# A change to a kernel

A Trainium2 kernel in raw Bass. Each change is traced through the code before it is run; then its result is given, and at the end why.

## The inputs

From the reference program:

~~~python
D_MODEL = 2048
BATCH = 1
SEQ = 256
DEPTH = 1
DEC_BATCH = 8
DEC_SEQ = 1
PAST_LEN = 2048
PAGE_SIZE = 128
HEAD_DIM = 128
H_DN = 8
H_MOBA = 8
W_DN = H_DN * HEAD_DIM
W_MOBA = H_MOBA * HEAD_DIM
W_MIX = W_DN + W_MOBA
CONV_W = 4
CONV_CH = 3 * W_DN
DN_CHUNK = 64
MOBA_BLOCK = 256
MOBA_TOPK = 3
MOBA_Q_CHUNK = 16
N_BUCKETS = 32
MAX_DISTANCE = 128
N_MEM = 256
H_X = 4
W_X = H_X * HEAD_DIM
D_FF = -(-(8 * D_MODEL) // (3 * 256)) * 256
ALPHA = (2 * DEPTH) ** 0.25
BETA_INIT = (8 * DEPTH) ** -0.25
LN_EPS = 1e-5
RMS_EPS = 1e-6
L2_EPS = 1e-6
OFF_ZA = 3 * W_DN
OFF_BA = 4 * W_DN
OFF_AA = OFF_BA + H_DN
OFF_QB = OFF_AA + H_DN
OFF_KB = OFF_QB + W_MOBA
OFF_VB = OFF_KB + W_MOBA
W_IN_COLS = OFF_VB + W_MOBA
kernel_name = 'hybrid_gdn_moba_decoder_step'
~~~

The reference program's inputs, by name, type and shape:

~~~text
x_prompt: float32 [1, 256, 2048]
x_sample: float32 [8, 1, 2048]
cache_k: float32 [1, 160, 128, 8, 128]
cache_v: float32 [1, 160, 128, 8, 128]
cache_mem_k: float32 [1, 8, 256, 4, 128]
cache_mem_v: float32 [1, 8, 256, 4, 128]
state_dn: float32 [1, 8, 8, 128, 128]
state_conv: float32 [1, 8, 3, 3072]
page_table: int32 [8, 16]
mem_prompt: float32 [1, 256, 2048]
w_in: float32 [1, 2048, 7184]
dn_conv_w: float32 [1, 4, 3072]
dn_a_log: float32 [1, 8]
dn_dt_bias: float32 [1, 8]
dn_norm_w: float32 [1, 128]
w_out: float32 [1, 2048, 2048]
rel_bias: float32 [32, 8]
x_wq: float32 [1, 2048, 512]
x_wkv: float32 [1, 2048, 1024]
x_wo: float32 [1, 512, 2048]
ffn_w1: float32 [1, 2048, 11264]
ffn_w2: float32 [1, 5632, 2048]
ln_g: float32 [1, 3, 2048]
ln_b: float32 [1, 3, 2048]
~~~

## The kernel

This version passes the check below. Parts that the changes do not touch are left out, as marked.

~~~python
from contextlib import ExitStack
import math
import numpy as np
import concourse.bass as bass
from concourse import mybir
F32 = mybir.dt.float32
F32R = mybir.dt.float32r
I32 = mybir.dt.int32
U32 = mybir.dt.uint32
ACT = mybir.ActivationFunctionType
ALU = mybir.AluOpType
AXX = mybir.AxisListType.X
ds = bass.ds
P = 128
D_MODEL = 2048
KC = D_MODEL // P
SEQ = 256
NSAMP = 8
T = SEQ + NSAMP
H = 8
HX = 4
N_MEM = 256
PAST = 2048
PAGE = 128
PAGES = PAST // PAGE
BLOCKS = PAST // 256
TOPK = 3
D_FF = 5632
CONV_W = 4
W_IN_COLS = 7184
ALPHA = 2.0 ** 0.25
SCALE = P ** -0.5
# ... lines 33 to 37 left out
_C = {}
# ... lines 39 to 42 left out
    _C[_name] = (_at, _width)
    _at += _width
C_COLS = _at
# ... lines 46 to 75 left out
class Steps:
    def __init__(self, sem, names, start=0):
        self.sem, self.start = sem, start
# ... lines 79 to 83 left out
    def begin(self, i):
        return i * self.n + self.start
def wait(eng, steps, name, i=0):
    eng.wait_ge(steps.sem, steps.at(name, i))
def build(nc, a, o):
    ctx = ExitStack()
    with ctx:
        def sb(name, shape, dt=F32, stack=ctx):
            return stack.enter_context(nc.sbuf_tensor(name, shape, dt))
        def sem(name):
            return ctx.enter_context(nc.semaphore(name))
        def steps(name, names, start=0):
            return Steps(sem(name), names, start)
        x_scratch = nc.dram_tensor("x_scratch", (2, P, KC, T), F32).ap()
        gr_scratch = nc.dram_tensor("gr_scratch", (H, OHW), F32).ap()
        pid_scratch = nc.dram_tensor("pid_scratch", (64, 8), I32).ap()
        C = sb("C", [P, C_COLS])
# ... lines 101 to 115 left out
        pj = sb("pj", [P, 32, T], stack=mix)
        qb = sb("qb", [P, H, T], stack=mix)
        kv = sb("kv", [P, 2 * H, T], stack=mix)
        conv_w = sb("conv_w", [P, CONV_W, 24], stack=mix)
        sconv = sb("sconv", [P, 24, NSAMP], stack=mix)
        edge = sb("edge", [P, 24, 3 + NSAMP], stack=mix)
# ... lines 122 to 131 left out
        scores = sb("scores", [P, PAGES, 64], stack=mix)
        pt = sb("pt", [P, 2 * TOPK, 64], stack=mix)
        pown = sb("pown", [P, NSAMP, H], stack=mix)
        smp = sb("smp", [P, 24, NSAMP], stack=mix)
        so = sb("so", [P, H, NSAMP], stack=mix)
# ... lines 137 to 144 left out
        pj_flat = pj[:].rearrange("p a n -> p (a n)")
# ... lines 146 to 170 left out
        kring = sb("kring", [P, 4, H, P], stack=sA)
        qrow = sb("qrow", [P, H, P], stack=sA)
        qdiag = sb("qdiag", [P, H, P], stack=sA)
        srow = sb("srow", [P, PAGES, H], stack=sA)
        ct = sb("ct", [P, 3, T], stack=sA)
        cs = sb("cs", [P, 2, T], stack=sA)
        rs = sb("rs", [P, 2, T], stack=sA)
        cwi = sb("cwi", [P, CONV_W, 3], stack=sA)
# ... lines 179 to 211 left out
        sC = ExitStack()
        att_q, att_k, att_v = (sb(n, [P, 2, SEQ], stack=sC) for n in ("att_q", "att_k", "att_v"))
        slope = sb("slope", [P, 2, SEQ], stack=sC)
        att_p = sb("att_p", [P, 2, SEQ], stack=sC)
        att_pt = sb("att_pt", [P, 3, P], stack=sC)
        vk_rows = sb("vk_rows", [P, 2, 4, P], stack=sC)
        astat = sb("astat", [P, 3, 2], stack=sC)
# ... lines 219 to 227 stand in the diff
        mean, rstd = sb("mean", [P, T]), sb("rstd", [P, T])
        sX = ExitStack()
        xq = sb("xq", [P, HX, T], stack=sX)
# ... lines 231 to 233 left out
        spare = C[:, _C["levels"][0]:]
# ... lines 235 to 258 left out
        psum_g = ctx.enter_context(nc.psum_tensor("psum_g", [P, 2, 512], F32))
        M = ctx.enter_context(nc.psum_tensor("M", [P, 6, 512], F32))
# ... lines 261 to 263 left out
        hi_done, raw_used, mm_done, psum_free = (sem(n) for n in ("hi_done", "raw_used", "mm_done", "psum_free"))
        out_done = sem("out_done")
        gr_done = sem("gr_done")
        conv_kept = sem("conv_kept")
        s_out = sem("s_out")
        s_pe = steps("s_pe", [f"t{g}" for g in range(16)] + ["rows", "ab", "abt", "cum", "gr"])
        s_act = steps("s_act", [f"hi{g}" for g in range(16)] + [
            "xs", "abh", "cw", "ln", "sc", "sc2", "abt", "beta", "exp", "ln1", "ea", "ngc", "eg", "dtot", "kdec",
            "sdec", "sbeta", "beta2", "gr", "brow"])
        s_dve = steps("s_dve", [f"lo{g}" for g in range(16)] + [
            "xs", "abl", "ab", "y", "mn", "sp", "g", "gsp", "bsp", "tot", "bdec",
            "cv0", "cv1", "cv1a", "cv2", "cv2a"])
# ... lines 276 to 286 stand in the diff
        d_ptab, d_pid = sem("d_ptab"), sem("d_pid")
        lv = range(LEVELS)
        b_pe = steps("b_pe", ["gcb", "kk", "kt", "vt", "qk"] + [f"{n}{l}" for l in lv for n in ("t1_", "xt_", "yt_")
                              if (n, l) != ("xt_", LEVELS - 1)] + ["kc", "u0", "s1", "u1", "s2", "o", "rms"])
        b_act = steps("b_act", ["q2", "v2", "egb", "dec", "kcn", "u0", "s1", "u1", "sq", "oc", "log", "rsq"])
        b_dve = steps("b_dve", ["da", "qd", "at0", "qkd", "vb", "rk", "kd"] + [f"{n}{l}" for l in lv for n in (
            "t1_", "x_", "y_") if (n, l) != ("x_", LEVELS - 1)] + ["sdec", "sf", "ow", "oz"], start=1)
        b_pool = steps("b_pool", ["tg", "k2", "x", "y"] + [f"cm{l}" for l in lv])
        e_pe = steps("e_pe", ["mem", "small", "rows", "own", "pt", "pown"])
        e_act = steps("e_act", ["mem", "small", "smp", "logits", "exp", "pt"])
        e_dve = steps("e_dve", ["pack", "prod", "last"] + [f"c{n}" for n in range(BLOCKS)] +
                      ["own", "max", "rsum", "norm", "diag", "pown"])
        e_out = sem("e_out")
        c_pe = steps("c_pe", ["sk", "tv", "sc", "ub", "pv", "tp", "so", "oo"], start=1)
        c_act = steps("c_act", ["ks", "qs", "vs", "tv", "e0", "e1", "tp"])
# ... lines 302 to 308 stand in the diff
        f_act = steps("f_act", ["sq", "log", "rsq", "hi0", "hi1"])
        f_dve = steps("f_dve", ["ow", "oz", "lo0", "lo1"])
        k_full = [sem(f"k_full{s}") for s in range(4)]
        k_used = sem("k_used")
# ... lines 313 to 315 left out
        l_pe = steps("l_pe", ["sum", "var"])
        l_act = steps("l_act", ["mean"] + [f"s{g}" for g in q4] + ["log", "rstd"] + [f"{n}{g}" for g in q4 for n in "ah"])
        l_dve = steps("l_dve", [f"c{g}" for g in q4] + [f"n{g}" for g in q4] + [f"lo{g}" for g in q4])
        xk_full, xv_full = sem("xk_full"), sem("xv_full")
        x_pool = steps("x_pool", [f"qd{b}" for b in range(NSAMP)])
# ... lines 321 to 330 left out
        STAGES = {}
# ... lines 332 to 337 left out
        def load_unit(sp, turn, u, src, nk=KC):
            sp.wait_ge(raw_used, turn * 4 + (u + 1))
            sp.dma_start(raw[:, u % 2, 0:nk], src).then_inc(raw_full[u % 2], 16)
        def upper(act, turn, u, nk=KC):
# ... lines 342 to 344 left out
        def lower(dve, turn, u, nk=KC):
# ... lines 346 to 348 left out
        def upper_next(act, turn, u, nk=KC):
            upper(act, turn, u + 1, nk) if u < 3 else upper(act, turn + 1, 0, nk)
        def lower_next(dve, turn, u, nk=KC):
            lower(dve, turn, u + 1, nk) if u < 3 else lower(dve, turn + 1, 0, nk)
# ... lines 353 to 359 left out
        def unit(pe, turn, u, x_hi, x_lo, width=T, nk=KC):
            pe.wait_ge(raw_used, turn * 4 + (u + 3))
            pe.wait_ge(psum_free, turn * 4 + (u + 1))
            products(pe, psum_g[:, u % 2, 0:width], u % 2, lambda w, s, k: w[:, s, k],
                     x_hi, x_lo, nk).then_inc(mm_done, 1)
        def unit_done(eng, turn, u):
            eng.wait_ge(mm_done, turn * 4 + (u + 3))
        def unit_slots(pe, turn, u, between):
            pe.wait_ge(raw_used, turn * 4 + (u + 3))
            pe.wait_ge(psum_free, turn * 4 + (u + 1))
# ... lines 370 to 381 left out
        XH, XL = (lambda k: xh[:, k]), (lambda k: xl[:, k])
        def settle(eng):
            eng.wait_ge(d_const, 16)
        E_OUT = 16 * 7
        GROUPS = [("w1a", "w2a", 0, 16), ("w1b", "w2b", 16, 16), ("w1c", "w2c", 32, 12)]
        FF = D_FF // P
        END = STAGES["w2c"][0] + STAGES["w2c"][1]
# ... lines 389 to 394 stand in the diff
            mem = a["mem_prompt"][0].rearrange("(t p) d -> p t d", p=P)
            xp = a["x_prompt"][0].rearrange("(t p) d -> p t d", p=P)
# ... lines 397 to 403 left out
            with sp.Fori(0, n) as i:
# ... lines 405 to 415 left out
            with sp.Fori(0, n) as i:
# ... lines 417 to 422 left out
            wait(sp, b_dve, "oz", 3)
            wait(sp, e_act, "smp")
            wait(sp, e_dve, "pown")
            sp.wait_ge(e_out, E_OUT)
            sp.wait_ge(gr_done, 16)
# ... lines 428 to 448 stand in the diff
            for u in (2, 3):
                load_unit(sp, turn_out, u, w_out[:, :, u * P:(u + 1) * P])
            with sp.Fori(1, n_out) as i:
                for u in range(4):
                    load_unit(sp, i + turn_out, u, w_out[:, :, ds((i * 4 + u) * P, P)])
            turn, _ = STAGES["xq"]
# ... lines 455 to 457 left out
            turn, _ = STAGES["xo"]
# ... lines 459 to 484 left out
        def _(pool):
            pool.sem_inc(turn_stored, 2)
# ... lines 487 to 495 left out
            pool.dma_start(x_scratch[1], xl[:].bitcast(F32)).then_inc(d_xs, 16)
            turn, n = STAGES["a"]
# ... lines 498 to 531 stand in the diff
                                        .unsqueeze(2).to_broadcast([P, 4, P]), ALU.mult).then_inc(b_pool.sem, 1)
                wait(pool, b_pool, "tg", i)
                settle(pool)
                nc.gpsimd.tensor_copy(k2[:].rearrange("p (h c) n -> p h (c n)", c=2),
                                      pj[:, ds(i * 2 + 8, 2), 0:SEQ]).then_inc(b_pool.sem, 1)
# ... lines 537 to 540 left out
                wait(pool, b_dve, "at0", i)
                for l in lv:
# ... lines 543 to 545 left out
                    mask = C[:, _C["levels"][0] + l * P:_C["levels"][0] + (l + 1) * P]
                    nc.gpsimd.tensor_tensor(cm[l % 2][:], at0[:], over(mask), ALU.mult).then_inc(b_pool.sem, 1)
                wait(pool, b_pool, f"cm{LEVELS - 1}", i)
# ... lines 549 to 556 stand in the diff
                                       vk_rows[:, par, n:n + 2]).then_inc(rows_out[par], 16)
                    wait(pool, c_dve, "st", 2 * i + par)
                    pool.dma_start(o["dn_sample"][0, ds(i * 2 + par, 1)].rearrange("a h d e -> d (a h) e"),
                                   state[:, par]).then_inc(state_out[par], 16)
                    pool.wait_ge(rows_out[par], i * 32 + 32)
                    pool.wait_ge(state_out[par], i * 16 + 16)
                    pool.sem_inc(turn_stored, 1)
            mix_room_free(pool)
            for b in range(NSAMP):
                for src, dst, full in ((a["cache_mem_k"], xk_rows, xk_full), (a["cache_mem_v"], xv_rows, xv_full)):
                    pool.dma_start(dst[:, b], src[0, b].rearrange("(t p) h d -> p t h d", p=P)).then_inc(full, 16)
            pool.wait_ge(psum_free, 4 * STAGES["xo"][0] + 2)
# ... lines 569 to 575 left out
        def _(act):
            act.sem_inc(psum_free, 2)
            act.sem_inc(a_act.sem, 1)
# ... lines 579 to 586 left out
            for src, dst in sync:
                act.dma_start(dst, src).then_inc(d_rows, 16)
# ... lines 589 to 593 left out
            for g in range(16):
                wait(act, s_pe, f"t{g}")
                dst = mem_h if g < 8 else xh
# ... lines 597 to 609 left out
            with act.Fori(0, n) as i:
                for u in range(4):
# ... lines 612 to 614 left out
                    nc.scalar.copy(mem_kv[:, ds(i * 4 + u, 1)].rearrange("p a n -> p (a n)"),
                                   psum_g[:, u % 2, 0:N_MEM]).then_inc(psum_free, 1)
# ... lines 617 to 641 left out
            act.dma_start(gr_scratch, gr).then_inc(gr_done, 16)
            turn, n = STAGES["q"]
            with act.Fori(0, n) as i:
                for u in range(4):
                    upper_next(act, i + turn, u)
                    unit_done(act, i + turn, u)
                    settle(act)
# ... lines 649 to 666 stand in the diff
                nc.scalar.activation(cs[:], ct[:, 0:2], ACT.Silu).then_inc(a_act.sem, 1)
                nc.scalar.activation(pj[:, ds(i + 16, 1)].rearrange("p a n -> p (a n)"), ct[:, 2],
# ... lines 669 to 678 stand in the diff
            nc.scalar.copy(sraw[:].rearrange("p (g n) -> p g n", g=4), M[0:64, 0:4]).then_inc(se_act.sem, 1)
            nc.scalar.copy(g_hc[:], gates[:, 0:2].rearrange("p c h -> p h c")).then_inc(se_act.sem, 1)
# ... lines 681 to 686 stand in the diff
                nc.scalar.copy(q2[:].rearrange("p (h c) n -> p h (c n)", c=2), pj[:, ds(i * 2, 2), 0:SEQ]).then_inc(b_act.sem, 1)
                nc.scalar.copy(v2[:].rearrange("p (h c) n -> p h (c n)", c=2), pj[:, ds(i * 2 + 16, 2), 0:SEQ]).then_inc(b_act.sem, 1)
                def evacuate(u):
                    unit_done(act, i + turn, u)
                    settle(act)
                    nc.scalar.copy(kv[:, ds(i * 4 + u, 1)].rearrange("p a n -> p (a n)"),
                                   psum_g[:, u % 2, 0:T]).then_inc(psum_free, 1)
                upper_next(act, i + turn, 0)
                wait(act, b_dve, "da", i)
# ... lines 696 to 720 left out
                nc.scalar.activation(flat(t1), M[:, 0], ACT.Ln, bias=RMS_EPS, scale=1.0 / P).then_inc(b_act.sem, 1)
                wait(act, b_act, "log", i)
                nc.scalar.activation(flat(t1), flat(t1), ACT.Exp, scale=-0.5).then_inc(b_act.sem, 1)
                evacuate(3)
            act.wait_ge(s_out, 64)
            wait(act, b_dve, "oz", 3)
            wait(act, e_pe, "mem")
# ... lines 728 to 730 left out
            ins.then_inc(e_act.sem, 1)
            wait(act, e_pe, "small")
            nc.scalar.copy(kvrows[:].rearrange("p k n -> p (k n)"), M[0:64, 4, 0:256])
            nc.scalar.copy(erows[0:72, 0], M[0:72, 5, 0:P])
            nc.scalar.copy(erows[:, 1:3].rearrange("p k n -> p (k n)"), M[0:96, 5, P:3 * P]).then_inc(e_act.sem, 1)
            nc.scalar.copy(smp[:], pj[:, 0:24, SEQ:T]).then_inc(e_act.sem, 1)
            wait(act, e_act, "small")
            for name, rows_, tile in (("mem_k", (N_MEM, HX), memk_rows), ("mem_v", (N_MEM, HX), mem_v)):
                act.dma_start(o[name][0, 0].rearrange("(t p) h d -> p t h d", p=P), tile[:]).then_inc(e_out, 16)
            for n, name in enumerate(("k_sample", "v_sample")):
                act.dma_start(o[name][0, :, 0].rearrange("b h d -> (b h) d"), kvrows[:, n]).then_inc(e_out, 16)
            act.dma_start(o["conv_prompt"][0, 0].rearrange("j (c p) -> (j c) p", p=P), erows[0:72, 0]).then_inc(e_out, 16)
            for half in range(2):
                act.dma_start(o["conv_sample"][0, 4 * half:4 * half + 4, 2].rearrange("b (c p) -> b c p", p=P),
                              erows[:, 1 + half]).then_inc(e_out, 16)
            act.dma_start(o["conv_sample"][0, :, 0:2], a["state_conv"][0, :, 1:3]).then_inc(conv_kept, 16)
            wait(act, e_pe, "rows")
            nc.scalar.activation(logits[:, 0:12].rearrange("p (g n) t -> p g (n t)", g=3), M[0:64, 0:3], ACT.Identity,
                                 bias=brow[:, 128:129], scale=SCALE)
            nc.scalar.activation(logits[:, 12:15].rearrange("p n t -> p (n t)"), M[0:64, 3, 0:384], ACT.Identity,
                                 bias=brow[:, 128:129], scale=SCALE).then_inc(e_act.sem, 1)
            wait(act, e_dve, "max")
            nc.scalar.activation(probs[:], probs[:], ACT.Exp, bias=pstat[:, 0:1], accum_out=pstat[:, 1:2]).then_inc(e_act.sem, 1)
            wait(act, e_pe, "pt")
            nc.scalar.copy(pt[:].rearrange("p j n -> p (j n)"), M[:, 0, 0:384]).then_inc(e_act.sem, 1)
            wait(act, e_dve, "pown")
            act.wait_ge(e_out, E_OUT)
            with act.Fori(0, 4) as i:
                for par in range(2):
                    j = 2 * i + par
                    def head(x):
                        return x[:, ds(j, 1), 0:SEQ].rearrange("p a n -> p (a n)")
                    act.wait_ge(c_pe.sem, c_pe.begin(j))
                    settle(act)
                    nc.scalar.copy(att_k[:, par], head(kv)).then_inc(c_act.sem, 1)
                    nc.scalar.mul(att_q[:, par], head(qb), SCALE).then_inc(c_act.sem, 1)
                    nc.scalar.copy(att_v[:, par], kv[:, ds(j + 8, 1), 0:SEQ].rearrange("p a n -> p (a n)")).then_inc(c_act.sem, 1)
                    wait(act, c_pe, "tv", j)
                    act.wait_ge(turn_stored, j + 1)
                    nc.scalar.copy(vk_rows[:, par].rearrange("p w n -> p (w n)"), M[:, 3]).then_inc(c_act.sem, 1)
                    wait(act, c_dve, "mx", j)
                    nc.scalar.activation(att_p[:, 0, 0:P], M[:, 0, 0:P], ACT.Exp, bias=astat[:, 0, 0:1],
                                         accum_out=astat[:, 1, 0:1]).then_inc(c_act.sem, 1)
                    nc.scalar.activation(att_p[:, 1], M[:, 0, 256:512], ACT.Exp, bias=astat[:, 0, 1:2],
                                         accum_out=astat[:, 1, 1:2]).then_inc(c_act.sem, 1)
                    wait(act, c_pe, "tp", j)
                    nc.scalar.copy(att_pt[:].rearrange("p w n -> p (w n)"), M[:, 1, 0:384]).then_inc(c_act.sem, 1)
            wait(act, c_dve, "oo", 7)
            nc.scalar.activation(att_p[:, 0, 0:64], so[:].rearrange("p h b -> p (h b)"), ACT.Square).then_inc(f_act.sem, 1)
            wait(act, f_pe, "rms")
            nc.scalar.activation(att_p[:, 0, 64:128], M[:, 4, 0:64], ACT.Ln, bias=RMS_EPS, scale=1.0 / P).then_inc(f_act.sem, 1)
            wait(act, f_act, "log")
            nc.scalar.activation(att_p[:, 0, 64:128], att_p[:, 0, 64:128], ACT.Exp, scale=-0.5).then_inc(f_act.sem, 1)
            wait(act, f_dve, "oz")
            act.wait_ge(d_xs, 32)
            nc.scalar.copy(xh[:, 0:8], pj[:, 0:8]).then_inc(f_act.sem, 1)
            nc.scalar.copy(xh[:, 8:16], qb[:]).then_inc(f_act.sem, 1)
            def layer_norm(i):
# ... lines 789 to 795 left out
                nc.scalar.activation(rstd[:], M[:, 1, 0:T], ACT.Ln, bias=LN_EPS, scale=1.0 / D_MODEL).then_inc(l_act.sem, 1)
                wait(act, l_act, "log", i)
                nc.scalar.activation(rstd[:], rstd[:], ACT.Exp, scale=-0.5).then_inc(l_act.sem, 1)
                for g in q4:
                    part = slice(4 * g, 4 * g + 4)
                    wait(act, l_dve, f"n{g}", i)
                    for k in range(4 * g, 4 * g + 4):
                        ins = nc.scalar.activation(xf[:, k], xf[:, k], ACT.Identity, bias=ln_gb[:, 1, i, k:k + 1],
                                                   scale=ln_gb[:, 0, i, k:k + 1])
# ... lines 805 to 830 left out
            nc.scalar.activation(xprob, psum_g[0:32, 0, 0:N_MEM], ACT.Exp, bias=xs_stat[:, 0:1],
                                 accum_out=xs_stat[:, 1:2]).then_inc(x_act.sem, 1)
            wait(act, x_pe, "dt")
            nc.scalar.copy(xpt.rearrange("p t n -> p (t n)"), psum_g[:, 1, 0:64]).then_inc(x_act.sem, 1)
# ... lines 835 to 837 left out
            nc.scalar.copy(xh[:, 0:4, SEQ:T], psum_g[:, 0, 256:288].rearrange("p (b h) -> p h b", h=HX)).then_inc(x_act.sem, 1)
# ... lines 839 to 842 left out
            for s1_, s2_, first, nk in GROUPS:
                turn, n = STAGES[s1_]
                with act.Fori(0, n) as i:
                    for u in range(4):
                        upper_next(act, i + turn, u)
                        if u % 2 == 0:
                            unit_done(act, i + turn, u)
                            act.wait_ge(psum_free, i * 4 + (4 * turn + u + 2))
                            nc.scalar.activation(sg[:], psum_g[:, 0, 0:T], ACT.Silu).then_inc(psum_free, 1)
                turn, n = STAGES[s2_]
                last = s2_ == "w2c"
                with act.Fori(0, n - last) as i:
                    for u in range(4):
                        upper_next(act, i + turn, u, nk if last else KC)
                if last:
                    for u in range(3):
                        upper_next(act, turn + n - 1, u, nk)
# ... lines 860 to 863 left out
            for half in range(2):
                wait(act, y_pe, f"s{half}")
                nc.scalar.copy(ys_rows[:, half * 1024:(half + 1) * 1024].rearrange("p (b n) -> p b n", b=2),
                               (psum_g[0:8, :] if half == 0 else M[0:8, 0:2])).then_inc(y_act.sem, 1)
# ... lines 868 to 874 stand in the diff
            for g in range(16):
                wait(dve, s_act, f"hi{g}")
# ... lines 877 to 899 left out
            nc.vector.tensor_tensor(y1, ab[:, :, 8:16], by_chunk(dt_bias), ALU.add).then_inc(s_dve.sem, 1)
# ... lines 901 to 903 left out
            nc.vector.scalar_tensor_tensor(y3, y1, 0.0, y2, ALU.max, ALU.add).then_inc(s_dve.sem, 1)
# ... lines 905 to 913 left out
            nc.vector.tensor_tensor(kdec[:], M[:, 2, 16:32].rearrange("p (h c) -> p h c", c=2), ngc[:],
                                    ALU.add).then_inc(s_dve.sem, 1)
            wait(dve, s_act, "beta2")
            nc.vector.tensor_tensor(bdec[:], bdec[:], beta[:], ALU.mult).then_inc(s_dve.sem, 1)
            for j in range(3):
                w = conv_w[:, j].unsqueeze(2).to_broadcast([P, 24, NSAMP])
# ... lines 920 to 922 left out
                if j:
                    wait(dve, s_dve, f"cv{j}")
                    nc.vector.tensor_tensor(sconv[:], sconv[:], ctmp, ALU.add).then_inc(s_dve.sem, 1)
            turn, n = STAGES["q"]
            with dve.Fori(0, n) as i:
# ... lines 928 to 963 stand in the diff
            nc.vector.max(best[:], gate[:]).then_inc(se_dve.sem, 1)
            wait(dve, se_dve, "best")
# ... lines 966 to 969 left out
            nc.vector.tensor_tensor(picked[:], best_f[:, 0:TOPK].unsqueeze(2).to_broadcast([64, TOPK, BLOCKS]),
                                    const("iota", 64).unsqueeze(1).to_broadcast([64, TOPK, BLOCKS]),
# ... lines 972 to 980 left out
            nc.vector.tensor_reduce(page_f[:, 0:6], pick_page[:].rearrange("p j s n -> p (j s) n"), AXX,
                                    ALU.add).then_inc(se_dve.sem, 1)
# ... lines 983 to 990 left out
            with dve.Fori(0, n) as i:
# ... lines 992 to 997 left out
                def vec(ins):
                    ins.then_inc(b_dve.sem, 1)
# ... lines 1000 to 1052 left out
            for n_ in range(BLOCKS):
# ... lines 1054 to 1056 left out
                for j in range(TOPK):
                    dst = probs[:, 256 * j:256 * (j + 1)]
# ... lines 1059 to 1176 left out
            def score(b):
                wait(dve, x_pe, f"b{b}")
                for t in range(2):
                    for h in range(HX):
                        last = nc.vector.tensor_tensor_reduce(
                            out=xk_rows[:, b, t, h], in0=xk_rows[:, b, t, h], in1=M[:, 4 + b % 2, h * P:(h + 1) * P],
                            scale=1.0, scalar=0.0, op0=ALU.mult, op1=ALU.add, accum_out=xs_col[:, t, 4 * b + h:4 * b + h + 1])
                last.then_inc(x_dve.sem, 1)
# ... lines 1185 to 1208 left out
            for u in range(4):
                lower_next(dve, turn, u)
                unit_done(dve, turn, u)
                for at_, banks in (((4 * u, M[:, 0:4, 0:T]),) if u % 2 == 0 else
                                   ((4 * u, M[:, 4:6, 0:T]), (4 * u + 2, psum_g[:, :, 0:T]))):
                    dst = xf[:, at_:at_ + banks.shape[1]]
# ... lines 1215 to 1267 left out
        def _(pe):
# ... lines 1269 to 1309 left out
            turn, n = STAGES["q"]
            with pe.Fori(0, n) as i:
# ... lines 1312 to 1332 stand in the diff
            last.then_inc(se_pe.sem, 1)
            turn, n = STAGES["b"]
            wait(pe, se_act, "rows")
            with pe.Fori(0, n) as i:
# ... lines 1337 to 1342 left out
                def delta(slot):
# ... lines 1344 to 1360 left out
                    elif slot < 5 + 2 * LEVELS and slot >= 5:
                        l, second = divmod(slot - 5, 2)
                        if not second:
                            wait(pe, b_pool, f"cm{l}", i)
                            if l:
                                wait(pe, b_dve, f"x_{l - 1}", i)
                            each(lambda w: col(0, w), lambda w: cm[l % 2][:, w], lambda w: xi[:, w])
                        else:
                            wait(pe, b_dve, f"t1_{l}", i)
# ... lines 1370 to 1403 left out
            wait(pe, b_dve, "oz", 3)
            wait(pe, b_act, "rsq", 3)
# ... lines 1406 to 1409 left out
            last.then_inc(e_pe.sem, 1)
            wait(pe, e_dve, "pack")
# ... lines 1412 to 1415 left out
            nc.tensor.transpose(M[0:96, 5, 2 * P:3 * P], epack[:, 168:264], ident).then_inc(e_pe.sem, 1)
            wait(pe, e_act, "mem")
            for page in range(PAGES):
                last = nc.tensor.transpose(M[0:64, page // 4, (page % 4) * P:(page % 4 + 1) * P], scores[:, page], ident)
            last.then_inc(e_pe.sem, 1)
            wait(pe, e_dve, "prod")
            wait(pe, e_act, "small")
            nc.tensor.matmul(M[0:64, 4, 0:1], prod[:].rearrange("p b h -> p (b h)"), ones[:, 0:1], start=True,
                             stop=True).then_inc(e_pe.sem, 1)
            wait(pe, e_dve, "norm")
            for t in range(6):
                last = nc.tensor.transpose(M[:, 0, t * 64:(t + 1) * 64], probs[:, t * P:(t + 1) * P], ident[0:64, 0:64])
            last.then_inc(e_pe.sem, 1)
            wait(pe, e_dve, "diag")
# ... lines 1430 to 1436 stand in the diff
                    pe.wait_ge(state_in[par], i * 16 + 16)
                    pe.wait_ge(c_dve.sem, c_dve.begin(j))
                    for h in range(H):
                        last = nc.tensor.matmul(psum_g[:, 0, h:h + 1], state[:, par, h],
                                                smp[:, 8 + h, ds(j, 1)], start=True, stop=True)
                    last.then_inc(c_pe.sem, 1)
# ... lines 1443 to 1447 left out
                    last.then_inc(c_pe.sem, 1)
# ... lines 1449 to 1454 left out
                    last.then_inc(c_pe.sem, 1)
                    wait(pe, c_dve, "dg", j)
                    for half in range(2):
                        last = nc.tensor.matmul(M[:, 4 + half], ones,
                                                udiag[:, 4 * half:4 * half + 4].rearrange("p h n -> p (h n)"),
# ... lines 1460 to 1468 stand in the diff
                    wait(pe, c_dve, "pn", j)
                    for w, (q, k) in enumerate(((0, 0), (1, 0), (1, 1))):
                        last = nc.tensor.transpose(M[:, 1, w * P:(w + 1) * P], att_p[:, q, k * P:(k + 1) * P], ident)
                    last.then_inc(c_pe.sem, 1)
                    wait(pe, c_dve, "st", j)
                    for h in range(H):
                        last = nc.tensor.matmul(psum_g[:, 0, 8 + h:9 + h], state[:, par, h], smp[:, h, ds(j, 1)],
                                                start=True, stop=True)
                    last.then_inc(c_pe.sem, 1)
# ... lines 1478 to 1480 left out
                    nc.tensor.matmul(M[:, 2, P:SEQ], vk_rows[:, par, 1], att_pt[:, 2], start=False,
                                     stop=True).then_inc(c_pe.sem, 1)
# ... lines 1483 to 1502 left out
            pe.wait_ge(psum_free, 4 * (turn + n) + 2)
# ... lines 1504 to 1509 left out
            def spread(b):
                wait(pe, x_pool, f"qd{b}")
                if b >= 2:
                    wait(pe, x_dve, f"t{b - 2}")
                nc.tensor.matmul(M[:, 4 + b % 2], ones, xq_diag[:, b % 2].rearrange("p h n -> p (h n)"), start=True,
                                 stop=True).then_inc(x_pe.sem, 1)
# ... lines 1516 to 1608 left out
~~~

## The check

Each version is built for the chip and then run in the instruction-level simulator with its race detector on. The run must end, and the outputs must be finite and agree with the reference within bounds. A version can fail by a data race, a semaphore race, a deadlock, NaN or inf, wrong values, a read of memory that it has not written, or a refusal by the build. The simulator fills memory that was never written with NaN and refuses most reads of bytes that still belong to an earlier tile.

## Change 1, to the kernel above

~~~diff
--- before.py
+++ after.py
@@ -219,9 +219,14 @@
         state = sb("state", [P, 2, H, P], stack=sC)
         udiag = sb("udiag", [P, H, P], stack=sC)
         uk = sb("uk", [P, H, P], stack=sC)
+        v_more = sb("v_more", [P, 2 * TOPK * P], stack=sC)
         u8 = sb("u8", [P, 4, H], stack=sC)
         sC.close()
-        vring = pj_flat[:, 8 * T:8 * T + 24 * P].rearrange("p (s j n) -> p s j n", s=4, j=6)
+        V_SLOT = 2 * TOPK * P
+        v_slots = [pj_flat[:, 8 * T + h * V_SLOT:8 * T + (h + 1) * V_SLOT] for h in range(5)]
+        v_slots += [v_more[:], scores[:].rearrange("p g n -> p (g n)")[:, 0:V_SLOT],
+                    C[:, _C["levels"][0]:_C["levels"][0] + V_SLOT]]
+        v_pages = [x.rearrange("p (t n) -> p t n", t=2 * TOPK) for x in v_slots]
         mix.close()
         xf = sb("xf", [P, KC, T])
         xt = sb("xt", [P, KC, T])
@@ -276,11 +281,13 @@
         s_pool = steps("s_pool", ["ab0", "neg", "relr"])
         mk_act = steps("mk_act", ["a0", "a1", "a2", "a3"])
         mk_pe = steps("mk_pe", ["a0", "a1", "a2", "a3"])
-        a_pe = steps("a_pe", ["qrow", "norm"])
-        a_act = steps("a_act", ["qrow", "silu_qk", "silu_v", "square", "log", "rsq"], start=1)
+        r_pool, r_pe, r_act, r_dve = (steps(f"r_{e}", [name]) for e, name in (
+            ("pool", "diag"), ("pe", "qrow"), ("act", "qrow"), ("dve", "scores")))
+        a_pe = steps("a_pe", ["norm"])
+        a_act = steps("a_act", ["silu_qk", "silu_v", "square", "log", "rsq"], start=1)
         a_dve = steps("a_dve", [f"w{s}" for s in range(3)] + [f"t{k}{s}" for k in (1, 2, 3) for s in range(3)] +
-                      ["smp", "q", "k", "scores"], start=1)
-        a_pool = steps("a_pool", ["diag", "cwi", "edge"])
+                      ["smp", "q", "k"])
+        a_pool = steps("a_pool", ["cwi", "edge"])
         se_pe = steps("se_pe", ["rows"])
         se_act = steps("se_act", ["rows", "ghc", "ptab"])
         se_dve = steps("se_dve", ["gate", "best", "best_i", "best_f", "picked", "pick", "page_f", "page_i"])
@@ -302,7 +309,7 @@
         c_dve = steps("c_dve", ["kv", "vm", "u", "dg", "sd", "mx", "uk", "st", "rc", "pn", "pw", "pv", "so", "oo"], start=1)
         slope_in, state_in, state_out, rows_out = ([sem(f"{n}{p}") for p in range(2)] for n in (
             "slope_in", "state_in", "state_out", "rows_out"))
-        v_full = [sem(f"v_full{p}") for p in range(4)]
+        v_full = [sem(f"v_full{h}") for h in range(H)]
         v_used = sem("v_used")
         turn_stored = sem("turn_stored")
         f_pe = steps("f_pe", ["rms"])
@@ -389,6 +396,16 @@
         def mix_room_free(eng):
             wait(eng, f_dve, "lo1")
             eng.wait_ge(turn_stored, 8 + 2)
+        SP_HEADS = 5
+        def load_values(eng, kind, i, par, heads):
+            for h in heads:
+                _, pages = nc.values_load_multi_w_load_instructions(
+                    pid_scratch[ds(i * 16 + (par * 8 + h), 1), 0:6], engines={kind}, min_val=0,
+                    max_val=a["cache_v"].shape[1] - 1)
+                eng.wait_ge(v_used, i * 16 + (par * 8 + h + 1))
+                for t in range(6):
+                    eng.dma_start(v_pages[h][:, t], a["cache_v"][0, ds(pages[t], 1), :, h].rearrange("a t d -> t (a d)"))\
+                       .then_inc(v_full[h], 16)
         @block.sync
         def _(sp):
             sp.dma_start(C[:], a["constants"]).then_inc(d_const, 16)
@@ -428,21 +445,12 @@
             sp.wait_ge(d_pid, 16)
             with sp.Fori(0, 4) as i:
                 for par in range(2):
-                    if par == 0:
-                        sp.wait_ge(c_pe.sem, c_pe.begin(i * 2))
+                    sp.wait_ge(turn_stored, i * 2 + (par + 1))
                     sp.dma_start(slope[:, par], bass.AP(gr_scratch.tensor, (i * 2 + par) * OHW, [[1, P], [1, SEQ]]))\
                       .then_inc(slope_in[par], 16)
-                    sp.wait_ge(turn_stored, i * 2 + (par + 1))
                     sp.dma_start(state[:, par], a["state_dn"][0, ds(i * 2 + par, 1)].rearrange("a h d e -> d (a h) e"))\
                       .then_inc(state_in[par], 16)
-                    for h in range(H):
-                        _, pages = nc.values_load_multi_w_load_instructions(
-                            pid_scratch[ds(i * 16 + (par * 8 + h), 1), 0:6], engines={mybir.EngineType.SP}, min_val=0,
-                            max_val=a["cache_v"].shape[1] - 1)
-                        sp.wait_ge(v_used, i * 16 + (par * 8 + h + 1))
-                        for t in range(6):
-                            sp.dma_start(vring[:, h % 4, t], a["cache_v"][0, ds(pages[t], 1), :, h].rearrange("a t d -> t (a d)"))\
-                              .then_inc(v_full[h % 4], 16)
+                    load_values(sp, mybir.EngineType.SP, i, par, range(SP_HEADS))
             mix_room_free(sp)
             sp.dma_start(xf[:], x_scratch[0]).then_inc(d_resid, 16)
             sp.dma_start(xt[:], x_scratch[1]).then_inc(d_resid, 16)
@@ -498,34 +506,43 @@
             k_pages = a["cache_k"][0]
             pages = a["page_table"]
             pool.wait_ge(psum_free, 4 * turn + 2)
-            with pool.Fori(0, n) as i:
+            def spread(i):
                 nc.gpsimd.tensor_tensor(qdiag[:], ident.unsqueeze(1).to_broadcast([P, H, P]),
                                         qb[:, :, ds(i + SEQ, 1)].to_broadcast([P, H, P]),
-                                        ALU.mult).then_inc(a_pool.sem, 1)
-                wait(pool, a_pool, "diag", i)
-                settle(pool)
-                nc.gpsimd.tensor_copy(cwi[:], conv_w[:].rearrange("p j (s h) -> p j s h", s=3)[:, :, :, ds(i, 1)]
-                                      .rearrange("p j s a -> p j (s a)")).then_inc(a_pool.sem, 1)
+                                        ALU.mult).then_inc(r_pool.sem, 1)
+            def load_pages(i):
                 for p in range(PAGES):
                     page = pool.value_load(pages[ds(i, 1), p:p + 1], min_val=0, max_val=k_pages.shape[0] - 1)
                     pool.wait_ge(k_used, i * PAGES + (p + 1))
                     pool.dma_start(kring[:, p % 4].rearrange("p h d -> p (h d)"),
                                    k_pages[ds(page, 1)].rearrange("a t h d -> t (a h d)")).then_inc(k_full[p % 4], 16)
+            def head_tables(i):
+                wait(pool, r_pool, "diag", i)
+                settle(pool)
+                nc.gpsimd.tensor_copy(cwi[:], conv_w[:].rearrange("p j (s h) -> p j s h", s=3)[:, :, :, ds(i, 1)]
+                                      .rearrange("p j s a -> p j (s a)")).then_inc(a_pool.sem, 1)
                 pool.wait_ge(psum_free, i * 4 + (4 * turn + 5))
                 settle(pool)
                 nc.gpsimd.tensor_copy(edge[:].rearrange("p (s h) n -> p s h n", s=3)[:, :, ds(i, 1), :]
                                       .rearrange("p s a n -> p s (a n)"),
                                       pj[:, 0:24].rearrange("p (s h) n -> p s h n", s=3)[:, :, ds(i, 1), SEQ - 3:T]
                                       .rearrange("p s a n -> p s (a n)")).then_inc(a_pool.sem, 1)
+            spread(0)
+            load_pages(0)
+            with pool.Fori(0, n - 1) as i:
+                wait(pool, r_pe, "qrow", i)
+                spread(i + 1)
+                head_tables(i)
+                load_pages(i + 1)
                 wait(pool, a_dve, "t32", i)
-                wait(pool, a_pool, "edge", i)
-                wait(pool, a_pe, "qrow", i)
+            head_tables(n - 1)
             wait(pool, se_dve, "page_i")
             pool.dma_start(pid_scratch, page_i[:]).then_inc(d_pid, 16)
             turn, n = STAGES["b"]
             def over(row, n=4):
                 return row.unsqueeze(1).to_broadcast([P, n, P])
             wait(pool, se_act, "ghc")
+            wait(pool, a_dve, "k", 7)
             pool.wait_ge(d_pid, 16)
             with pool.Fori(0, n) as i:
                 nc.gpsimd.tensor_tensor(tg[:], over(const("tri")), g_hc[:, ds(i * 2, 2)].rearrange("p h c -> p (h c)")
@@ -549,8 +566,13 @@
                 wait(pool, b_dve, "sf", i)
                 pool.dma_start(o["dn_prompt"][0, 0, ds(i * 2, 2)].rearrange("h d e -> d h e"), sf[:]).then_inc(s_out, 16)
                 wait(pool, b_dve, "oz", i)
+            wait(pool, b_dve, "oz", 3)
+            wait(pool, e_act, "smp")
+            wait(pool, e_dve, "pown")
+            pool.wait_ge(e_out, E_OUT)
             with pool.Fori(0, 4) as i:
                 for par in range(2):
+                    load_values(pool, mybir.EngineType.Pool, i, par, range(SP_HEADS, H))
                     wait(pool, c_act, "tv", 2 * i + par)
                     for n, name in ((0, "v_prompt"), (2, "k_prompt")):
                         pool.dma_start(o[name][0, 0, :, ds(i * 2 + par, 1)].rearrange("(t p) a d -> p t (a d)", p=P),
@@ -649,18 +671,17 @@
                     nc.scalar.copy(qb[:, ds(i * 4 + u, 1)].rearrange("p a n -> p (a n)"),
                                    psum_g[:, u % 2, 0:T]).then_inc(psum_free, 1)
             turn, n = STAGES["a"]
-            with act.Fori(0, n) as i:
-                wait(act, a_pe, "qrow", i)
-                with_scores = i * PAGES + 4
-                act.wait_ge(k_used, with_scores)
-                nc.scalar.copy(qrow[:].rearrange("p (a h) n -> p a (h n)", a=2), M[:, 0:2]).then_inc(a_act.sem, 1)
-                for u in range(4):
-                    upper_next(act, i + turn, u)
-                    unit_done(act, i + turn, u)
-                    settle(act)
-                    dst = pj[:, ds(i + 8 * u, 1)].rearrange("p a n -> p (a n)")
-                    nc.scalar.activation(dst, psum_g[:, u % 2, 0:T],
-                                         ACT.Copy if u < 3 else ACT.Silu).then_inc(psum_free, 1)
+            def queries(i):
+                wait(act, r_pe, "qrow", i)
+                act.wait_ge(k_used, i * PAGES + 4)
+                nc.scalar.copy(qrow[:].rearrange("p (a h) n -> p a (h n)", a=2), M[:, 0:2]).then_inc(r_act.sem, 1)
+            def project(i, u):
+                upper_next(act, i + turn, u)
+                unit_done(act, i + turn, u)
+                settle(act)
+                nc.scalar.activation(pj[:, ds(i + 8 * u, 1)].rearrange("p a n -> p (a n)"), psum_g[:, u % 2, 0:T],
+                                     ACT.Copy if u < 3 else ACT.Silu).then_inc(psum_free, 1)
+            def convolved(i):
                 wait(act, a_dve, "t32", i)
                 wait(act, a_dve, "smp", i)
                 wait(act, a_pool, "edge", i)
@@ -669,10 +690,24 @@
                                      ACT.Silu).then_inc(a_act.sem, 1)
                 wait(act, a_act, "silu_qk", i)
                 nc.scalar.activation(rs[:], cs[:], ACT.Square).then_inc(a_act.sem, 1)
+            def norms(i):
                 wait(act, a_pe, "norm", i)
                 nc.scalar.activation(rs[:], M[:, 2:4, 0:T], ACT.Ln, bias=L2_EPS).then_inc(a_act.sem, 1)
                 wait(act, a_act, "log", i)
                 nc.scalar.activation(rs[:], rs[:], ACT.Exp, scale=-0.5).then_inc(a_act.sem, 1)
+            queries(0)
+            for u in range(4):
+                project(0, u)
+            with act.Fori(0, n - 1) as i:
+                queries(i + 1)
+                project(i + 1, 0)
+                convolved(i)
+                project(i + 1, 1)
+                norms(i)
+                project(i + 1, 2)
+                project(i + 1, 3)
+            convolved(n - 1)
+            norms(n - 1)
             for r in range(NSAMP):
                 act.dma_start(ptab_i[r * H:(r + 1) * H], a["page_table"][r:r + 1].to_broadcast([H, PAGES])).then_inc(d_ptab, 16)
             wait(act, se_pe, "rows")
@@ -681,6 +716,7 @@
             act.wait_ge(d_ptab, 16 * NSAMP)
             nc.scalar.copy(ptab[:], ptab_i[:]).then_inc(se_act.sem, 1)
             turn, n = STAGES["b"]
+            wait(act, a_dve, "k", 7)
             with act.Fori(0, n) as i:
                 act.wait_ge(b_dve.sem, b_dve.begin(i))
                 settle(act)
@@ -868,7 +904,7 @@
         @block.vector
         def _(dve):
             dve.sem_inc(raw_used, 2)
-            for done in (a_dve, b_dve, c_dve):
+            for done in (b_dve, c_dve):
                 dve.sem_inc(done.sem, 1)
             dve.sem_inc(gl_done, 2)
             dve.sem_inc(k_used, 4)
@@ -928,36 +964,56 @@
                 for u in range(4):
                     lower_next(dve, i + turn, u)
             turn, n = STAGES["a"]
-            with dve.Fori(0, n) as i:
-                wait(dve, a_act, "qrow", i)
-                dve.wait_ge(a_dve.sem, a_dve.begin(i))
-                for u in range(4):
-                    lower_next(dve, i + turn, u)
-                    for p in range(4 * u, 4 * u + 4):
-                        dve.wait_ge(k_full[p % 4], i * 64 + 16 * (p // 4 + 1))
-                        for h in range(H):
-                            last = nc.vector.tensor_tensor_reduce(
-                                out=kring[:, p % 4, h], in0=kring[:, p % 4, h], in1=qrow[:, h], scale=1.0,
-                                scalar=0.0, op0=ALU.mult, op1=ALU.add, accum_out=srow[:, p, h:h + 1])
-                        last.then_inc(k_used, 1)
+            head = lambda s, i: pj[:, ds(i + 8 * s, 1)].rearrange("p a n -> p (a n)")
+            def score(i, pages_):
+                for p in pages_:
+                    dve.wait_ge(k_full[p % 4], i * 64 + 16 * (p // 4 + 1))
+                    for h in range(H):
+                        last = nc.vector.tensor_tensor_reduce(
+                            out=kring[:, p % 4, h], in0=kring[:, p % 4, h], in1=qrow[:, h], scale=1.0,
+                            scalar=0.0, op0=ALU.mult, op1=ALU.add, accum_out=srow[:, p, h:h + 1])
+                    last.then_inc(k_used, 1)
+            def keep_scores(i):
+                dve.wait_ge(k_used, i * PAGES + (PAGES + 4))
+                nc.vector.tensor_copy(scores[:, :, ds(i * H, H)], srow[:]).then_inc(r_dve.sem, 1)
+            def convolve(i):
                 wait(dve, a_pool, "cwi", i)
-                head = lambda s: pj[:, ds(i + 8 * s, 1)].rearrange("p a n -> p (a n)")
                 dve.wait_ge(psum_free, i * 4 + (4 * turn + 5))
                 for s in range(3):
-                    nc.vector.tensor_scalar(ct[:, s], head(s), cwi[:, 3, s:s + 1], None, ALU.mult).then_inc(a_dve.sem, 1)
+                    nc.vector.tensor_scalar(ct[:, s], head(s, i), cwi[:, 3, s:s + 1], None, ALU.mult).then_inc(a_dve.sem, 1)
                 for k in (1, 2, 3):
                     for s in range(3):
                         wait(dve, a_dve, f"t{k - 1}{s}" if k > 1 else f"w{s}", i)
-                        nc.vector.scalar_tensor_tensor(ct[:, s, k:SEQ], head(s)[:, 0:SEQ - k], cwi[:, 3 - k, s:s + 1],
+                        nc.vector.scalar_tensor_tensor(ct[:, s, k:SEQ], head(s, i)[:, 0:SEQ - k], cwi[:, 3 - k, s:s + 1],
                                                        ct[:, s, k:SEQ], ALU.mult, ALU.add).then_inc(a_dve.sem, 1)
                 nc.vector.tensor_tensor(ct[:, :, SEQ:T], ct[:, :, SEQ:T],
                                         sconv[:].rearrange("p (s h) b -> p s h b", s=3)[:, :, ds(i, 1), :]
                                         .rearrange("p s a b -> p s (a b)"), ALU.add).then_inc(a_dve.sem, 1)
+            def normalise(i):
                 wait(dve, a_act, "rsq", i)
-                nc.vector.scalar_tensor_tensor(head(0), cs[:, 0], SCALE, rs[:, 0], ALU.mult, ALU.mult).then_inc(a_dve.sem, 1)
-                nc.vector.tensor_tensor(head(1), cs[:, 1], rs[:, 1], ALU.mult).then_inc(a_dve.sem, 1)
-                dve.wait_ge(k_used, i * PAGES + (PAGES + 4))
-                nc.vector.tensor_copy(scores[:, :, ds(i * H, H)], srow[:]).then_inc(a_dve.sem, 1)
+                nc.vector.scalar_tensor_tensor(head(0, i), cs[:, 0], SCALE, rs[:, 0], ALU.mult, ALU.mult).then_inc(a_dve.sem, 1)
+                nc.vector.tensor_tensor(head(1, i), cs[:, 1], rs[:, 1], ALU.mult).then_inc(a_dve.sem, 1)
+            wait(dve, r_act, "qrow", 0)
+            for u in range(4):
+                lower_next(dve, turn, u)
+                score(0, range(4 * u, 4 * u + 4))
+            keep_scores(0)
+            with dve.Fori(0, n - 1) as i:
+                lower_next(dve, i + (turn + 1), 0)
+                convolve(i)
+                wait(dve, r_act, "qrow", i + 1)
+                wait(dve, r_dve, "scores", i)
+                score(i + 1, range(0, 4))
+                lower_next(dve, i + (turn + 1), 1)
+                score(i + 1, range(4, 8))
+                lower_next(dve, i + (turn + 1), 2)
+                normalise(i)
+                score(i + 1, range(8, 12))
+                lower_next(dve, i + (turn + 1), 3)
+                score(i + 1, range(12, 16))
+                keep_scores(i + 1)
+            convolve(n - 1)
+            normalise(n - 1)
             wait(dve, se_act, "rows")
             nc.vector.tensor_reduce(gate[:], sraw[:].rearrange("p (n t) -> p n t", n=BLOCKS), AXX, ALU.add).then_inc(se_dve.sem, 1)
             wait(dve, se_dve, "gate")
@@ -1312,21 +1368,30 @@
                 for u in range(4):
                     unit(pe, i + turn, u, XH, XL)
             turn, n = STAGES["a"]
-            with pe.Fori(0, n) as i:
-                wait(pe, a_pool, "diag", i)
-                if True:
-                    pe.wait_ge(a_act.sem, a_act.begin(i))
+            def spread(i):
+                wait(pe, r_pool, "diag", i)
                 for half in range(2):
                     last = nc.tensor.matmul(M[:, half], ones, qdiag[:, 4 * half:4 * half + 4].rearrange("p h n -> p (h n)"),
                                             start=True, stop=True)
-                last.then_inc(a_pe.sem, 1)
-                for u in range(4):
-                    unit(pe, i + turn, u, XH, XL)
+                last.then_inc(r_pe.sem, 1)
+            def norms(i):
                 wait(pe, a_act, "square", i)
                 for s in range(2):
                     last = nc.tensor.matmul(M[:, 2 + s, 0:T], ones, rs[:, s], start=True, stop=True)
                 last.then_inc(a_pe.sem, 1)
-            wait(pe, a_dve, "scores", 7)
+            spread(0)
+            for u in range(4):
+                unit(pe, turn, u, XH, XL)
+            with pe.Fori(0, n - 1) as i:
+                wait(pe, r_act, "qrow", i)
+                spread(i + 1)
+                unit(pe, i + (turn + 1), 0, XH, XL)
+                unit(pe, i + (turn + 1), 1, XH, XL)
+                norms(i)
+                unit(pe, i + (turn + 1), 2, XH, XL)
+                unit(pe, i + (turn + 1), 3, XH, XL)
+            norms(n - 1)
+            wait(pe, r_dve, "scores", 7)
             pe.wait_ge(a_act.sem, a_act.begin(8))
             for page in range(PAGES):
                 last = nc.tensor.transpose(M[0:64, page // 4, (page % 4) * P:(page % 4 + 1) * P], scores[:, page], ident)
@@ -1430,7 +1495,7 @@
             nc.tensor.matmul(M[:, 1, 0:64], const("ones", 64), own_diag[:], start=True, stop=True).then_inc(e_pe.sem, 1)
             wait(pe, e_act, "pt")
             wait(pe, e_dve, "pown")
-            pe.sem_inc(v_used, 4)
+            pe.sem_inc(v_used, H)
             with pe.Fori(0, 4) as i:
                 for par in range(2):
                     j = 2 * i + par
@@ -1460,9 +1525,9 @@
                                                 start=True, stop=True)
                     last.then_inc(c_pe.sem, 1)
                     for h in range(H):
-                        pe.wait_ge(v_full[h % 4], i * (4 * 96) + 96 * (2 * par + h // 4 + 1))
+                        pe.wait_ge(v_full[h], i * (2 * 96) + 96 * (par + 1))
                         for t in range(6):
-                            last = nc.tensor.matmul(psum_g[:, 1, h:h + 1], vring[:, h % 4, t],
+                            last = nc.tensor.matmul(psum_g[:, 1, h:h + 1], v_pages[h][:, t],
                                                     pt[:, t, ds(i * 16 + (par * 8 + h), 1)], start=(t == 0), stop=(t == 5))
                         last.then_inc(v_used, 1)
                     pe.drain().then_inc(c_pe.sem, 1)
~~~

### Trace

1. The diff, in order.
 - Allocation: `v_more` (768 fp32 per partition) joins stack sC. `vring` becomes eight slots: five in `pj_flat`, then `v_more`, `scores`, and `C` from `levels`.
 - Steps: `r_pool`, `r_pe`, `r_act`, `r_dve` are new. `a_pe`, `a_act`, `a_dve`, `a_pool` lose names, and `a_dve` loses its start of 1. `v_full` grows to 8.
 - `load_values`: new helper for SP (heads 0-4) and Pool (5-7).
 - SP: `slope` now waits on `turn_stored`, not `c_pe`.
 - Pool, ACT, DVE, PE stage a: software pipelined by one head. `wait(..., a_dve, "k", 7)` is added on Pool and ACT.
 - Pool stage c: four added waits, then value loads.
 - PE: `v_used` starts at `H`, and values are read from `v_pages`.

2. Slot geometry. `pj` is 32 x 264 = 8448 columns. The five slots run from 2112 to 2112 + 3840 = 5952, which is row 22.5. Rows 0-7 (`xh[:, 0:8]` is copied from them) and rows 24-31 (the Silu gate) are untouched. The sample columns of rows 0-23 were saved by `smp`, and both loaders wait for `e_act` "smp". `scores` has 1024 columns, so 768 fit. The level masks are 128 columns each, so 768 needs six level widths or following columns; LEVELS is left out. With 128-wide chunks, doubling gives six or seven. Hidden `pj_flat` views at 146 to 170 cannot be checked.

3. Who last touches the new slot bytes? `scores` is last read in print by the page transposes before `e_pe` "rows", and `e_dve` "pown" lies after them. The masks are read by Pool up to `cm{LEVELS - 1}`, before "oz" of turn 3. `v_more` may overlay earlier stages' tiles, `sf` included: `act.wait_ge(s_out, 64)` stands before ACT's "smp", which Pool awaits. The outgoing DMAs are 2 + 2 + 1 + 2 = 7, matching `E_OUT`. PE's release `pe.sem_inc(v_used, H)` also follows "pt" and "pown". These accesses are ordered.

4. Value counts. A load at turn j, head h waits for 8j + h + 1. With 8 credits, j=0, h=7 needs 8 and passes; j=1, h=0 needs 9, meaning head 0 of turn 0 was consumed; j=7, h=7 needs 64, meaning 56 heads consumed. PE is the sole producer and completes matmuls in program order per the Trainium skill's TensorE page. Each slot has its own semaphore, with 6 x 16 = 96 per turn; PE waits `i * (2 * 96) + 96 * (par + 1)`, giving 96 at j=0 and 768 at j=7. The next turn's DMAs start only after the slot is consumed, so full counts cannot mix.

5. Can Pool and PE block each other in stage c? Pool at j needs turn j-1's heads 5-7 consumed. Those need SP's heads 0-4 of j-1, issued once `turn_stored` >= j, hence turn j-2 stored. That is strictly earlier work. Pool then waits "tv" and "st" of j, which PE reaches after finishing j-1. No cycle. Pool wrote `pid_scratch` itself and passed `d_pid` 16 before stage b, so its register loads see landed data.

6. Is `slope` overwritten early now that the `c_pe` wait is gone? At j=2 SP needs `turn_stored` 3, so turn 0 was stored, which required `c_dve` "st" of turn 0. The name "mx" precedes "st" in that count, so the score and max work of that parity is finished. At j=0 the printed waits above (`pown`, `e_out`) free the area. The line reading `slope` is left out; its place before the max is what the step names show.

7. Stage a, page ring and query rows. Pool `spread(i + 1)` waits `r_pe` qrow i, so PE has read `qdiag`. PE `spread(i + 1)` waits `r_act` qrow i, so banks M 0-1 are drained. ACT `queries(i + 1)` waits `k_used` 16(i+1) + 4: 20 for i=0 means 16 pages scored, so `qrow` is free; for i=6 it is 116, or 112 pages. `load_pages(0)`, p=4 waits 5, one page scored. DVE waits `r_dve` scores i before rewriting `srow`. All hold.

8. Stage a, convolution tiles. `a_dve` has 3 + 9 + 3 = 15 names, start 0, and its initial increment is dropped with the start. "t32" of i is 15i + 12. DVE issues convolve(i), then normalise(i), then convolve(i+1), matching the name order. ACT's write of `cs` in convolved(i) needs "t32" i, which includes "k" of i-1. DVE's rewrite of `ct` follows "rsq" of the previous head, after both Silus. `cwi` is rewritten only after Pool's `wait(pool, a_dve, "t32", i)`. `edge` is awaited by ACT before the Silu overwrites `pj`.

9. Banks and `a_act`: five names, start 1, still credited by `act.sem_inc(a_act.sem, 1)`. PE norms(i) writes M 2-3 after "square" i, which follows "log" of i-1 in ACT's count. Its neighbour spread(i+1) writes M 0-1, other banks. `a_act.begin(8)` = 41 is reached at the last "rsq".

10. Does the interleaving lock? In iteration i, PE runs spread(i+1), units 0 and 1, norms(i), units 2 and 3. Unit 0's lower half came from the preceding `lower_next(..., 3)`; unit 1's from `lower_next(dve, i + (turn + 1), 0)` at the head of DVE's iteration. ACT runs queries(i+1), project 0, convolved(i), project 1, norms(i). convolved(i) needs DVE convolve(i) and Pool's edge, both before page scoring or loading of i+1. norms(i) needs PE after unit 1, whose upper half came in project 0. DVE's lower of unit 3 may await the upper in project 2; that follows norms(i), which needs nothing DVE has not done. normalise(i) then waits "rsq", independent of it. Pool's `load_pages(i + 1)` can stall until pages are scored, but edge(i) and spread(i+1) are already issued. The prologue and n - 1 = 7 trips plus epilogue total 8 turns of units and lowers.

11. The removed ending. PE formerly awaited the last `a_dve` step; now only `r_dve` "scores" 7 and `a_act.begin(8)`. Normalise(7) may still run while PE transposes `scores` and ACT writes `sraw`, `g_hc`, `ptab`. Do those tiles share bytes with `cs` or `rs`? Their allocations are left out. The stage-b writers that read normalised heads, `q2` and `k2`, are protected by the two new waits for "k" 7 (15*7 + 15 = 120). This stays an unseen overlap, not a shown fault.

12. Legality. Pool only touches SBUF and DRAM; the new DMAs are plain copies into 128 partitions with 512-byte rows, allowed from Pool. The stationary operand of the value matmuls keeps shape [128, 128]. `spread` and `score` are redefined later but called before. The 3 KiB growth of sC is small against what the page ring's stack shares, and the total cannot be formed.

13. Weighing. Every printed hand-off closes. The riskiest new access is Pool's write into `v_more`, `scores` and the masks, closed by `wait(pool, e_dve, "pown")` with `pool.wait_ge(e_out, E_OUT)` and `v_used`. Residual risk is an aliased tile in left-out lines, above all at step 11, giving a race. The forecast is a pass.

Verdict before the run: it passes the check (chance of passing: 75 in 100).

### Result

The version failed with a data race.

~~~text
RaceCondition: Single-core race (core 0)
WRITE(state) without proper synchronization with prior op READ(state) which is PE instruction #3828, but this WRITE is only synchronized with PE instructions through #3806. The current op is SDMA packets on HWDGE queue of SP (qSPDynamicHW) engines 0,1,2,3,4,5,6,7,8,9,10,11,12,13,14,15 (#136 on engine 0).
Prior Instruction I-8704 :  PE Matmult out=[dt.float32@psum_g_set+8:[[1024, 128], [1, 1]]] in=[dt.float32@smp_set:R[PE_tmp_8702][[192, 128], [1, 1]], dt.float32@state_set:[[2048, 128], [1, 128]]] start_tensor_calc=True stop_tensor_calc=True tile_size=(128, 128) tile_position=(0, 0) 
Current Instruction I-295 :  SP DMACopy out=[dt.float32@state_set:[[2048, 128], [128, 8], [1, 128]], R64[SP_bcreg0_lo:SP_bcreg0_hi]] in=[dt.float32@state_dn_set:R[SP_tmp_293][[128, 128], [16384, 8], [1, 128]], R64[SP_bcreg0_lo:SP_bcreg0_hi]] queue=qSPDynamicHW mode=Copy oob_is_err=True cce_op=AluOpType.bypass single_packet=False ant_dge_precooked=True  update:S[state_in0]+=16
~~~

## Trying a fix

The current op is SP's DMA into `state`; the prior op is PE instruction #3828, while the write is ordered only after PE through #3806. Output `psum_g` column 8 with `smp` identifies head 0 of `psum_g[:, 0, 8 + h:9 + h]`, the "so" product, which PE runs after `c_dve` "st". Pool raises `turn_stored` after "st" and the stores, without awaiting "so". At turn 2, SP's remaining wait is for 3: two credits plus turn 0 stored. The change deleted `sp.wait_ge(c_pe.sem, c_pe.begin(i * 2))`, which covered PE's last reads. A repair must order turn j-2's "so" before turn j's load. Waiting for `v_used` 8j + 1, with eight credits, means head 0 of turn j-1 was consumed, later in PE order. SP needs that count anyway for value head 0.

~~~diff
--- before.py
+++ after.py
@@ -447,4 +447,5 @@
                 for par in range(2):
                     sp.wait_ge(turn_stored, i * 2 + (par + 1))
+                    sp.wait_ge(v_used, i * 16 + (par * 8 + 1))
                     sp.dma_start(slope[:, par], bass.AP(gr_scratch.tensor, (i * 2 + par) * OHW, [[1, P], [1, SEQ]]))\
                       .then_inc(slope_in[par], 16)
~~~

For turn 2 the new wait asks for 17, nine heads released, so turn 0's "so" is behind it in PE order. Turn 0 asks for 1 and passes on PE's credits. No cycle appears: PE reaches head 0 of turn j-1 with state, slope and values already issued for that turn. `slope` gains the same ordering. The remaining risk is a second race hidden in later turns or in the reused slots and left-out lines. Chance of passing: 85 in 100.

The patched version passed the check.

The run confirms that ordering both loads behind head 0 of turn j-1 removes the race and exposes no second one; the patched version was not run on a chip. It cures the fault and keeps the split value loads and the stage-a pipeline. It gives up overlap: the `state` and `slope` loads can no longer start between turn j-2's "so" and that head. `wait(pool, c_pe, "so", 2 * i + par)` before `pool.sem_inc(turn_stored, 1)` is another place.

## Why change 1 failed

"st" releases two independent readers, Pool's store and PE's "so" matmuls; a credit that follows one says nothing of the other. The deleted wait, at par 0, covered both parities. The later `v_used` count serves because, by the Trainium skill's TensorE page, matmuls complete in program order. The skill's big-picture page calls unsynchronised concurrent access a real hazard, so a chip could multiply by the next state (not run).

The trace in hindsight. Step 6 went wrong. It asked "Is `slope` overwritten early now that the `c_pe` wait is gone?" and checked only `slope`. The deleted wait stood ahead of the `state` load too. That `turn_stored` already preceded that load may have made it look covered, but the trace did not list who reads `state` after "st". The printed PE lines did.

Step 13's "Every printed hand-off closes" is therefore false, and its doubt was placed at step 11 instead.

Step 5 also miscounts. With two initial credits, SP's wait for `turn_stored` >= j before turn j-1 shows turn j-3 stored, not j-2. Its conclusion of no cycle survives, since the work is still earlier.

To carry over. When a wait ahead of several DMAs is removed, list every reader of each destination buffer and find the remaining count that follows its last read; a "stored" credit covers the store, not another engine that the same step released.
